# Hybrid layer: forgetting attention and RWKV-7 recurrence with output projection

A Trainium2 kernel in Tile, and a series of changes to it. Each change is traced through the code, then its result is given.

The kernel normalises the input into split-fp16 blocks `u` and projects them in four passes, a generator `fill` whose steps are issued between the hops of the RWKV recurrence. Pass 0 feeds the recurrence and the forget gates, and `forget` writes their running sums to `c_d`; passes 1 to 3 produce queries, keys, values and gates for the attention heads. Attention then walks `steps`, eight heads by `NT` rows of 128 queries: `scores` forms logits and the running maximum, `weights` takes the exponential and splits it into two fp16 halves in `hl`, a DMA transpose turns `hl` into `ht`, and `output` multiplies by the values. Both branches are projected with `w_out`, added to the residual and normalised. Tracked tile accesses order the engines and DMAs, and pool slots limit how far work runs ahead.

## The inputs

The reference program's inputs, by name, type and shape:

~~~text
x: float32 [1, 4096, 1024]
meta: float32 [16, 1024]
norm_w: float32 [1, 1024]
w_in: float32 [1, 1024, 4232]
b_f: float32 [1, 8]
mu_shift: float32 [1, 1664]
w0: float32 [1, 512]
w_up: float32 [1, 64, 512]
a0: float32 [1, 512]
a_up: float32 [1, 64, 512]
k_k: float32 [1, 512]
k_a: float32 [1, 512]
r_k: float32 [1, 8, 64]
gn_w: float32 [1, 512]
gn_b: float32 [1, 512]
w_out: float32 [1, 1024, 1024]
final_norm_w: float32 [1024]
~~~

## The kernel

This version passes the check below. Parts that the changes do not touch are left out, as marked.

~~~python
import math
from contextlib import ExitStack
import concourse.bass as bass
import concourse.tile as tile
from concourse import mybir
from concourse._compat import with_exitstack
F32 = mybir.dt.float32
F32R = mybir.dt.float32r
F16 = mybir.dt.float16
BF16 = mybir.dt.bfloat16
AF = mybir.ActivationFunctionType
ALU = mybir.AluOpType
PSUM = bass.MemoryType.PSUM
DRAM = bass.MemoryType.DRAM
P = 128
D = 1024
KT = D // P
N_META = 16
HD = 64
NB = 256
C = 32
KAPPA = math.exp(-0.5)
NORM_EPS = 1e-6
GN_EPS = 64e-5
D_FOX = 512
COL_Q, COL_K, COL_V, COL_FL, COL_ZF = 0, 512, 1024, 1536, 1544
COL_R = 2056
COL_ZR = COL_R + 3 * 512 + 128
NRG = 13
U_SCALE = 2.0 ** 10
W_SCALE = 2.0 ** 15
UNSCALE = 1.0 / (U_SCALE * W_SCALE)
QK_SCALE = 2.0 ** 10
PR = (300000, 290000, 295000, 100000, 3000, 97000, 100000, 3000)
NREST = 26
SEG = 1024
CH = 1024
NHL, NSP, NHT = 5, 7, 9
PE_SHARE, PE_LATE = 20, 33
HEADS = (4, 5, 0, 1, 2, 3, 6, 7)
FILL = 1.0
PASS_OF = (2, 2, 1, 3)
QM = 12
AHEAD = 4
RATE = 0.265
LEAD = 6
LAG = 6
PARTS = ((0, 0), (0, 1), (1, 0))
P_SHIFT = 15 * math.log(2.0)
class Ordered:
    def __init__(self, tc, eng):
        self.tc, self.eng, self.mode, self.last = tc, eng, None, None
        self.info = mybir.DependencyInfo(mybir.DependencyClass.NoSync, mybir.DependencyReason.DATA)
    def __getattr__(self, name):
        f = getattr(self.eng, name)
        if self.mode is None or name in ("dma_start", "dma_start_transpose"):
            return f
        def call(*args, **kw):
            r = f(*args, **kw)
            if self.mode == "note":
                self.last = r.ins
            elif self.last is not None:
                self.tc.add_manual_dep(r.ins, self.last.name, self.info, reason="order")
            return r
        return call
@with_exitstack
def hymba_kernel(ctx: ExitStack, tc, x, meta, norm_w, w_in, b_f, mu_shift, w0, w_up, a0, a_up,
                 k_k, k_a, r_k, gn_w, gn_b, w_out, final_norm_w, out, stop_after=None):
    nc = tc.nc
    SEQ = x.shape[0]
    T = SEQ + N_META
    NFULL = SEQ // NB
    NT = SEQ // P
    TP = SEQ + P
    G, SP = nc.gpsimd, nc.sync
    V, A, PE = (Ordered(tc, e) for e in (nc.vector, nc.scalar, nc.tensor))
    def order(mode):
        V.mode = A.mode = PE.mode = mode
    def mm(o, l, r, start=True, stop=True):
        PE.matmul(o, lhsT=l, rhs=r, start=start, stop=stop)
    def acc(o, pairs):
        n = o.shape[-1]
        for k, (l, r) in enumerate(pairs):
            mm(o, l, r, k == 0, k == 23)
            if k % QM == QM - 1 and (n == NB or k == 23):
                yield QM * n / NB * (1 if n == NB else 24 / QM) / 48
    def bc(ap, shape):
        return ap.to_broadcast(shape)
    const = ctx.enter_context(tc.tile_pool(name="const", bufs=1, side="left"))
    dram = ctx.enter_context(tc.tile_pool(name="dram", bufs=1, space=DRAM))
    NBLK = NFULL + 1
    u_d = [dram.tile([P, 2, KT, NB], F16, name=f"u_d{b}") for b in range(NBLK)]
    yr_d = dram.tile([4, P, TP], F32, name="yr_d")
    ident = const.tile([P, P], F32, name="ident")
# ... lines 95 to 97 left out
    tri = const.tile([P, P], F32, name="tri")
# ... lines 99 to 101 left out
    onesb = const.tile([P, 2], BF16, name="onesb")
    G.memset(onesb, 1.0)
    blk = const.tile([P, P], F32, name="blk")
# ... lines 105 to 107 left out
    epsv = const.tile([P, 2], F32, name="epsv")
    G.memset(epsv[:, 0:1], GN_EPS)
    G.memset(epsv[:, 1:2], P_SHIFT)
    half = const.tile([P, 2], F32, name="half")
# ... lines 112 to 115 left out
    nw = const.tile([P, KT], F32, name="nw")
    SP.dma_start(nw, norm_w[0].rearrange("(k p) -> p k", p=P))
    def prep_weights(pools, ranges, WU, n_out, nb_out=None, width=P, wu=None):
# ... lines 119 to 121 left out
        for (c0, ncol) in ranges:
            if pieces and sum(m for (_, m) in pieces[-1][1]) + ncol <= width:
                pieces[-1][1].append((c0, ncol))
            else:
                pieces.append((off, [(c0, ncol)]))
            off += ncol
        def load(off, cols):
            n = sum(m for (_, m) in cols)
            wst = wpool.tile([P, KT, width], F32, tag=f"wst{width}", name="wst", bufs=wb)
            a = 0
            for (c0, m) in cols:
                dq().dma_start(wst[:, :, a:a + m], w_in[0, :, c0:c0 + m].rearrange("(k p) n -> p k n", p=P))
                a += m
            return wst
        wst = load(*pieces[0])
        yield 2
        for ip, (off, cols) in enumerate(pieces):
            if WU is None:
                WU = wu()
            n = sum(m for (_, m) in cols)
            eng.tensor_tensor(out=wst[:, :, :n], in0=wst[:, :, :n],
                              in1=bc(nw.unsqueeze(2), [P, KT, n]), op=ALU.mult)
            A.activation(WU[:, 1, :, off:off + n].bitcast(BF16), wst[:, :, :n], AF.Square)
            yield 1
# ... lines 146 to 148 left out
            pss = wps.tile([P, 2], F32, tag=wtag, name="pss")
# ... lines 150 to 153 left out
            ss = wpool.tile([P, 2], F32, tag="ss", name="ss")
            sc = wpool.tile([P, 2], F32, tag="sc", name="sc")
# ... lines 156 to 161 left out
            no = n_out[:, g0:g0 + ng]
            G.tensor_tensor(out=sc[:, :ng], in0=ss[:, :ng], in1=bc(half[:, 0:1], [P, ng]), op=ALU.pow)
            G.tensor_tensor(out=no, in0=ss[:, :ng], in1=bc(half[:, 1:2], [P, ng]), op=ALU.pow)
            yield 1
            psb = wps.tile([P, 2, 256], F32, tag=wtag, name="psb")
            for g in range(ng):
                m = min(P, n - g * P)
                mm(psb[:, 0, g * P:g * P + m], bc(sc[:, g:g + 1], [P, P]), ident[:, :m])
                if nb_out is not None:
                    mm(psb[:, 1, g * P:g * P + m], bc(n_out[:, g0 + g:g0 + g + 1], [P, P]), ident[:, :m])
            V.scalar_tensor_tensor(out=wst[:, :, :n], in0=wst[:, :, :n], scalar=W_SCALE,
                                   in1=bc(psb[:, 0, :n].unsqueeze(1), [P, KT, n]),
                                   op0=ALU.mult, op1=ALU.mult)
            if nb_out is not None:
                V.tensor_copy(nb_out[:, off:off + n], psb[:, 1, :n])
            A.activation(WU[:, 0, :, off:off + n], wst[:, :, :n], AF.Copy)
            V.tensor_tensor(out=WU[:, 1, :, off:off + n], in0=wst[:, :, :n], in1=WU[:, 0, :, off:off + n],
                            op=ALU.subtract)
            if ip + 1 < len(pieces):
                wst = load(*pieces[ip + 1])
            yield 2
    blocks = [(b, b * NB, NB) for b in range(NFULL)] + [(NFULL, SEQ, N_META)]
    def h_rows(t0, n):
        res = []
        if t0 < N_META:
            k = min(n, N_META - t0)
            res.append((0, k, meta[t0:t0 + k, :]))
        a = max(t0, N_META)
        if a < t0 + n:
            res.append((a - t0, t0 + n - a, x[a - N_META:t0 + n - N_META, :]))
        return res
    NJ = NT + 1
    qk_d = [dram.tile([5, P, TP], F16, name=f"qk_d{p}") for p in range(4)]
    v_d = [dram.tile([TP, 2 * P], F16, name=f"v_d{p}") for p in range(4)]
    zf_d = [dram.tile([TP, P], F32, name=f"zf_d{p}") for p in range(4)]
    zr_d = dram.tile([4, P, TP], F32, name="zr_d")
    c_d = dram.tile([8, TP], F32, name="c_d")
    cs_d = [dram.tile([2, TP], F32, name=f"cs_d{p}") for p in range(4)]
    yf_d = dram.tile([SEQ, D_FOX], F32, name="yf_d")
    hp_d = dram.tile([SEQ, D], F32, name="hp_d")
    p_d = dram.tile([NRG, P, TP], F32, name="p_d")
    blk2h = const.tile([P, 2], F32, name="blk2h")
# ... lines 204 to 206 left out
    scs = const.tile([P, 4, 2, 2], F32, name="scs")
    ls = ctx.enter_context(ExitStack())
    wp1 = ls.enter_context(tc.tile_pool(name="wp1", bufs=4, side="left"))
    fi = ls.enter_context(tc.tile_pool(name="fi", bufs=2, side="left"))
    f1 = ls.enter_context(tc.tile_pool(name="f1", bufs=2, side="left"))
    ps_in = ctx.enter_context(tc.tile_pool(name="ps_in", bufs=2, space=PSUM, side="left"))
    with ExitStack() as rs:
        def rpool(name, bufs, **kw):
            return rs.enter_context(tc.tile_pool(name=name, bufs=bufs, side="right", **kw))
# ... lines 216 to 222 left out
        nR = wr.tile([P, 14], F32, name="nR")
        s1 = wr.tile([P, 14], F32, name="s1")
        s2 = wr.tile([P, 14], F32, name="s2")
        wunit = lambda pool: pool.tile([P, 2, KT, 256], F16, tag="w", name="wu")
        with ExitStack() as st0:
            xp = st0.enter_context(tc.tile_pool(name="xp", bufs=2, side="right"))
            wprep = st0.enter_context(tc.tile_pool(name="wprep", bufs=2, side="right"))
            xts = {}
            def load_x(bi):
                b, t0, n = blocks[bi]
                xts[bi] = []
                for s in range(-(-n // P)):
                    m = min(P, n - s * P)
                    xt = xp.tile([P, D], F32, tag="xt", name="xt", bufs=5)
                    if m < P:
                        V.memset(xt, 0.0)
                    for (o, k, src) in h_rows(t0 + s * P, m):
                        (A if bi < 2 else SP).dma_start(xt[o:o + k, :], src)
                    xts[bi].append(xt)
            def make_u(bi):
# ... lines 243 to 245 left out
                u = (fi if bi < 2 else xp).tile([P, 2, KT, NB], F16, tag="u", name="u")
                for s, xt in enumerate(xts.pop(bi)):
                    xs = xp.tile([P, 2, D], F16, tag="xs", name="xs")
                    ss = xp.tile([P, 1], F32, tag="xss", name="xss")
                    rst = xp.tile([P, 1], F32, tag="xrs", name="xrs")
# ... lines 251 to 264 left out
            muT = wr.tile([P, NRG], F32, name="muT")
            SP.dma_start(muT, mu_shift[0].rearrange("(g p) -> p g", p=P))
            wR = []
            def prep_R(j, q=A):
                n = min(256, NRG * P - j * 256)
                wR.append(wunit(wp1 if j < 3 else wp2))
                g = slice(2 * j, 2 * j + n // P)
                c0 = COL_R + 256 * j
                pools = (wprep, (ps_mm, "mm"), V if j == 0 else G, 2, lambda: q)
                ranges, width = ([(c0, P), (c0 + P, P)], P) if j == 0 else ([(c0, n)], 256)
                for _ in prep_weights(pools, ranges, wR[j], nR[:, g], width=width):
                    pass
                V.tensor_scalar(out=nR[:, g], in0=nR[:, g], scalar1=UNSCALE, scalar2=None, op0=ALU.mult)
                V.tensor_tensor(out=s2[:, g], in0=nR[:, g], in1=muT[:, g], op=ALU.mult)
                V.tensor_tensor(out=s1[:, g], in0=nR[:, g], in1=s2[:, g], op=ALU.subtract)
# ... lines 280 to 290 left out
            def pvec(ap, nm):
                t = wr.tile([P, 4], F32, name=nm)
                SP.dma_start(t, ap.rearrange("(g p) -> p g", p=P))
                return t
# ... lines 295 to 301 left out
            ka1 = wr.tile([P, 4], F32, name="ka1")
            ka2 = wr.tile([P, 4], F32, name="ka2")
            G.tensor_scalar(out=ka1, in0=kaT, scalar1=0.5, scalar2=None, op0=ALU.mult)
            G.tensor_scalar(out=ka2, in0=kaT, scalar1=-0.5, scalar2=1.0, op0=ALU.mult, op1=ALU.add)
            wup = wr.tile([65, 512], F32, name="wup")
            SP.dma_start(wup[0:64, :], w_up[0])
            SP.dma_start(wup[64:65, :], w0)
            aup = wr.tile([P, 512], F32, name="aup")
            SP.dma_start(aup[64:128, :], a_up[0])
            mtri = wr.tile([P, P], F32, name="mtri")
# ... lines 312 to 316 left out
            mask = wr.tile([P, 64], F32, name="mask")
# ... lines 318 to 326 left out
            xinit = wr.tile([P, 8, C], BF16, name="xinit")
# ... lines 328 to 332 left out
            WF = wr.tile([P, 2, KT, 8], F16, name="WF")
            nfl = wr.tile([P, 1], F32, name="nfl")
            nflb = wr.tile([P, 8], F32, name="nflb")
            lf = wr.tile([P, NJ, 8], F32, name="lf")
            V.memset(lf, 0.0)
            bfb = wr.tile([P, 8], F32, name="bfb")
# ... lines 339 to 351 left out
        S = tmpp.tile([P, 4, HD], F32, tag="S", name="S0", bufs=3)
        V.memset(S, 0.0)
        def load_u(bi):
            b, t0, n = blocks[bi]
            if n < NB:
                return u_tail
            if u_first:
                return u_first.pop(0)
            u = fi.tile([P, 2, KT, NB], F16, tag="u", name="fu")
            fq.dma_start(u, u_d[b])
            return u
        u_tail = fi.tile([P, 2, KT, C], F16, name="u_tail", bufs=1)
# ... lines 364 to 367 left out
        def in_proj(bi, u, j):
# ... lines 369 to 371 left out
            ps = ps_in.tile([P, 2, NB], F32, tag="in", name="ps_in")
            prt = fi.tile([P, 2, NB], F32, tag="prt", name="prt")
# ... lines 374 to 383 left out
            if n == NB:
                cars[j] = prj.tile([P, 2], F32, tag=f"car{j}", name="car")
# ... lines 386 to 388 left out
        def qk_weights(p, w, pool):
            n = f1.tile([P, 2], F32, tag="n", name="fn")
            yield from prep_weights(wpools, [(COL_Q + p * P, P), (COL_K + p * P, P)], None, n,
                                    wu=lambda: w.setdefault("wqk", wunit(pool)))
            g = f1.tile([P, 1], F32, tag="g", name="fg")
            V.tensor_tensor(out=g, in0=n[:, 0:1], in1=n[:, 1:2], op=ALU.mult)
            V.tensor_scalar(out=g, in0=g, scalar1=HD ** -0.5, scalar2=None, op0=ALU.mult)
            psg = ps_in.tile([P, 4], F32, tag="in", name="psg")
            mm(psg[:, 0:1], blk, g)
            mm(psg[:, 1:3], bc(g, [P, P]), blk2h)
            gs = f1.tile([P, 4], F32, tag="gs", name="gs")
            V.tensor_scalar(out=gs[:, 0:3], in0=psg[:, 0:3], scalar1=1e-8, scalar2=None, op0=ALU.max)
            sq = fi.tile([P, 1], F32, tag="sqs", name="sqs", bufs=4)
# ... lines 402 to 409 left out
        def vz_weights(p, w, pool):
            n = f1.tile([P, 2], F32, tag="n", name="fn")
            nb = fi.tile([P, 2 * P], F32, tag="nb", name="fnb", bufs=3)
            yield from prep_weights(wpools, [(COL_V + p * P, P), (COL_ZF + p * P, P)], None, n, nb,
                                    wu=lambda: w.setdefault("wvz", wunit(pool)))
            V.tensor_scalar(out=nb[:, 0:P], in0=nb[:, 0:P], scalar1=0.5 / QK_SCALE, scalar2=None, op0=ALU.mult)
            V.tensor_scalar(out=nb[:, P:], in0=nb[:, P:], scalar1=UNSCALE, scalar2=None, op0=ALU.mult)
            w.update(nb=nb)
        def qk_block(p, w, bi, u):
            b, t0, n = blocks[bi]
            wqk = w["wqk"]
            ps = ps_in.tile([P, 2, NB], F32, tag="in", name="ps_qk")
            qk = fi.tile([P, 5, NB], F16, tag="qk", name="qk")
# ... lines 423 to 432 left out
        def vz_block(p, w, bi, u):
# ... lines 434 to 437 left out
            ps = ps_in.tile([P, 2, 2 * P], F32, tag="in", name="ps_vz")
# ... lines 439 to 441 left out
            vt = fi.tile([P, 2, 2, 2, HD], F16, tag="vt", name="vt")
# ... lines 443 to 459 left out
        def fl_block(bi, u):
            b, t0, n = blocks[bi]
            ns = -(-n // P)
            m = min(n, P)
            psf = ps_in.tile([P, 2, 8], F32, tag="in", name="psf")
            for s in range(ns):
                yield from acc(psf[:m, s], [(u[:, h, kt, s * P:s * P + m], WF[:, ww, kt])
                                            for kt in range(KT) for (h, ww) in PARTS])
            V.tensor_tensor(out=lf[:m, 2 * b:2 * b + ns], in0=psf[:m, :ns],
                            in1=bc(nflb[:m].unsqueeze(1), [m, ns, 8]), op=ALU.mult)
        def t1k():
            return fi.tile([P, 256], F32, tag="t1k", name="t1k", bufs=2)
        zn = fi.tile([P, 4], F32, name="zn", bufs=1)
        def gate_weights(j, w, pool):
            yield from prep_weights(wpools, [(COL_ZR + 256 * j, P), (COL_ZR + 256 * j + P, P)], None,
                                    zn[:, 2 * j:2 * j + 2], wu=lambda: w.setdefault("wz", wunit(pool)))
            V.tensor_scalar(out=zn[:, 2 * j:2 * j + 2], in0=zn[:, 2 * j:2 * j + 2], scalar1=0.5 * UNSCALE,
                            scalar2=None, op0=ALU.mult)
        def gate_block(w, j, bi, u):
            b, t0, n = blocks[bi]
            ps = ps_in.tile([P, 2, NB], F32, tag="in", name="ps_zr")
            zt = fi.tile([P, 2, NB], F32, tag="prt", name="zt2")
            th = fi.tile([P, 2, NB], F32, tag="prt", name="th2")
# ... lines 483 to 491 left out
        def forget():
            for ja in range(0, NJ, 9):
                nj = min(9, NJ - ja)
                N = nj * 8
                t3 = t1k()
                e, s, s2_ = (t3[:, i * N:(i + 1) * N] for i in range(3))
                xl = lf[:, ja:ja + nj]
                xx = xl.rearrange("p j h -> p (j h)")
                V.tensor_tensor(out=xl, in0=xl, in1=bc(bfb.unsqueeze(1), [P, nj, 8]), op=ALU.add)
                V.scalar_tensor_tensor(out=e, in0=xx, scalar=-1.0, in1=xx, op0=ALU.mult, op1=ALU.max)
                A.activation(e, e, AF.Exp, scale=-1.0)
                acc = e
                V.tensor_scalar(out=s, in0=e, scalar1=2.0, scalar2=None, op0=ALU.add)
                V.reciprocal(s, s)
                V.tensor_tensor(out=s, in0=s, in1=e, op=ALU.mult)
                V.tensor_tensor(out=s2_, in0=s, in1=s, op=ALU.mult)
                V.tensor_scalar(out=acc, in0=s2_, scalar1=2.0 / 15, scalar2=2.0 / 13, op0=ALU.mult, op1=ALU.add)
                for dd in (11, 9, 7, 5, 3, 1):
                    V.tensor_tensor(out=acc, in0=acc, in1=s2_, op=ALU.mult)
                    V.tensor_scalar(out=acc, in0=acc, scalar1=2.0 / dd, scalar2=None, op0=ALU.add)
                V.tensor_tensor(out=acc, in0=acc, in1=s, op=ALU.mult)
                V.scalar_tensor_tensor(out=xx, in0=xx, scalar=0.0, in1=acc,
                                       op0=ALU.min, op1=ALU.subtract)
                yield 1
            last = f1.tile([8, 2], F32, tag="rowl", name="rowl")
            V.memset(last, 0.0)
            for j0 in range(0, NJ, 2):
                k = min(2, NJ - j0)
                psc = ps_in.tile([8, 2, P], F32, tag="in", name="fpsc")
                for j in range(k):
                    mm(psc[:, j], lf[:, j0 + j], tri)
                row = t1k()[:8]
                for j in range(k):
                    V.tensor_scalar(out=row[:, j * P:(j + 1) * P], in0=psc[:, j],
                                    scalar1=last[:, 0:1] if j == 0 else row[:, j * P - 1:j * P],
                                    scalar2=None, op0=ALU.add)
                last = f1.tile([8, 2], F32, tag="rowl", name="rowl")
                V.tensor_copy(last[:, 0:1], row[:, k * P - 1:k * P])
                SP.dma_start(c_d[:, j0 * P:(j0 + k) * P], row[:, :k * P])
                yield 1
        def scaled_sums(p):
            ct = fi.tile([P, 5 * NB // 2], F32, tag="qk", name="ct")[:, :2 * NJ].rearrange("p (h j) -> p h j", h=2)
            fq.dma_start(ct, c_d[2 * p:2 * p + 2].rearrange("h (q j) -> q h j", q=P))
            G.tensor_tensor(out=ct, in0=ct, in1=bc(scs[:, p, 1].unsqueeze(2), [P, 2, NJ]), op=ALU.mult)
            fq.dma_start(cs_d[p].rearrange("h (q j) -> q h j", q=P), ct)
        wd = [{} for _ in range(6)]
        unit = lambda f, *a: lambda bi, u: f(*a, bi, u)
        pair_units = lambda p: [unit(qk_block, p, wd[p]), unit(vz_block, p, wd[p])]
        passes = [
# ... lines 541 to 543 left out
            pair_units(3) + [unit(gate_block, wd[4 + j], j) for j in range(2)]]
        prep = [((1, 0), (-1, 0), qk_weights(2, wd[2], wp1)), ((1, 1), (0, 0), vz_weights(2, wd[2], wp1)),
                ((2, 0), (0, 1), qk_weights(0, wd[0], wp1)), ((2, 1), (0, 2), vz_weights(0, wd[0], wp1)),
                ((2, 2), (1, 0), qk_weights(1, wd[1], wp1)), ((2, 3), (1, 1), vz_weights(1, wd[1], wp1)),
                ((3, 0), (2, 0), qk_weights(3, wd[3], wp1)), ((3, 1), (2, 1), vz_weights(3, wd[3], wp1)),
                ((3, 2), (2, 2), gate_weights(0, wd[4], wp1)), ((3, 3), (2, 3), gate_weights(1, wd[5], wp1))]
        prep = [[*x, 0] for x in prep]
        ended = (-1, 0)
        done = [0] * 4
        def step():
            while prep and (prep[0][1] <= ended or prep[0][3] < 1):
                what = next(prep[0][2], None)
                if what is not None:
                    prep[0][3] += 1
                    return what
                prep.pop(0)
            return 0
        beside_ = []
        def run_pass(i):
            nonlocal ended, fq
            if i >= 2:
                fq = G
            for ip, ph in enumerate(phases):
                us = [load_u(bi) for bi in ph]
                for j, f in enumerate(passes[i]):
                    while prep and prep[0][0] <= (i, j):
                        if step():
                            yield 0.3 if i >= 2 else 0.05
                    for bi, u in zip(ph, us):
                        yield from f(bi, u)
                        if beside_ and next(beside_[0], None) is None:
                            beside_.pop()
                        if i > 0 or ip >= 4:
                            if step() == 1 and i >= 2:
                                step()
                    if ip == len(phases) - 1:
                        ended = (i, j)
                done[i] += len(ph)
                if i > 0 and ip == (len(phases) - 2 if i == 1 else 1):
                    for p in range(4):
                        if PASS_OF[p] == i:
                            scaled_sums(p)
            if i == 0:
                beside_.append(forget())
        def projections():
            for i in range(4):
                yield from run_pass(i)
        fill = projections()
        with tc.high_priority(offset=PR[7]):
            while done[0] < min(LEAD, NBLK):
                next(fill)
        def rwkv_pre(st):
            pr, ns, t0 = st["pr"], st["ns"], st["t0"]
# ... lines 597 to 601 left out
            v3 = lambda ap: ap.rearrange("p g (c t) -> p (g c) t", t=C)
            B4 = lambda t4: bc(t4.unsqueeze(2), [P, 4, ns])
            tw = tmpp.tile([65, P], F32, tag="tw", name="tw")
            V.memset(tw[64:65, :], 1.0)
            A.activation(tw[0:64, :ns], pr[0:64, 12, sl], AF.Tanh)
            psw = ps_mm.tile([P, 512], F32, tag="mm", name="psw")
            mm(psw[:ns], tw[:, :ns], wup)
            yield
            thw = tmpp.tile([P, 512], F32, tag="t1", name="thw")
            A.activation(thw[:ns], psw[:ns], AF.Tanh, scale=0.5)
            V.tensor_scalar(out=thw[:ns], in0=thw[:ns], scalar1=1.0, scalar2=None, op0=ALU.add)
            psc = ps_mm.tile([P, 4, P], F32, tag="mm", name="psc")
# ... lines 614 to 616 left out
            Pt = tmpp.tile([P, 4, 4, C + 1], F32, tag="Pt", name="Pt")
# ... lines 618 to 620 left out
            PC = big.tile([P, 4, nch], F32, tag="PC", name="PC")
            V.tensor_copy(PC, Pt[:, :, :, C])
            iP = tmpp.tile([P, 4, ns], F32, tag="iP", name="iP")
            A.activation(iP, psc[:, :, :ns], AF.Exp, scale=-1.0)
            psa = ps_mm.tile([P, 4, P], F32, tag="mm", name="psa")
# ... lines 626 to 628 left out
            tha = tmpp.tile([P, 4, ns], F32, tag="tha", name="tha")
            for g in range(4):
                A.activation(tha[:, g], psa[:, g, :ns], AF.Tanh, scale=0.5, bias=a0T[:, g:g + 1])
            kk0 = tmpp.tile([P, 4, ns], F32, tag="kk0", name="kk0")
            V.tensor_tensor(out=kk0, in0=Kk, in1=B4(kkT), op=ALU.mult)
            t1 = tmpp.tile([P, 4, ns], F32, tag="t1", name="t1")
            A.activation(t1, kk0, AF.Square)
            pss = ps_mm.tile([P, 8], F32, tag="mm", name="psk")
# ... lines 637 to 639 left out
            rn2 = tmpp.tile([P, 8], F32, tag="rn2", name="rn2")
            V.tensor_scalar(out=rn2[:ns], in0=pss[:ns], scalar1=2.0, scalar2=2e-12, op0=ALU.mult, op1=ALU.add)
            V.reciprocal(rn2[:ns], rn2[:ns])
            psr = ps_mm.tile([P, 4, P], F32, tag="mm", name="psr")
# ... lines 644 to 650 left out
            AR = big.tile([P, 4, 4, 2, C], F32, tag="AR", name="AR")[:, :, :nch]
            BK = tmpp.tile([P, 4, 4, 2, C], F32, tag="BK", name="BK")[:, :, :nch]
# ... lines 653 to 665 left out
            SC = big.tile([P, 4, 4, 2 * C], F32, tag="SC", name="SC")
            AB = tmpp.tile([P, 4, 4, C], F32, tag="t1", name="AB")
            for c0 in range(0, nch, 2):
                w = min(2, nch - c0)
                psx = ps_sx.tile([P, 2, 4, 64], F32, tag="sx", name="psx")
# ... lines 671 to 686 left out
            a_d = dram.tile([nh, C, C], F32, name="a_d", tag="a_d", bufs=3)
            x_d = dram.tile([nh, C, C], F32, name="x_d", tag="x_d", bufs=3)
# ... lines 689 to 691 left out
            Am = tmpp.tile([P, C * C], F32, tag="Am", name="Am")
# ... lines 693 to 696 left out
            X = tmpp.tile([P, 8, C], F32, tag="X", name="X", bufs=2)
            tm = tmpp.tile([P, 8, C], F32, tag="tm", name="tm")
# ... lines 699 to 706 left out
            XT = big.tile([P, 4, 4, C], F32, tag="XT", name="XT")
# ... lines 708 to 712 left out
        def rwkv_pre2(st):
# ... lines 714 to 717 left out
            psv = ps_mm.tile([P, 4, P], F32, tag="mm", name="psv")
            for g in range(4):
                PE.transpose(psv[:ns, g], Vv[:, g], ident)
            VT = tmpp.tile([P, 2, 4, HD], F32, tag="iP", name="VT")
            A.activation(VT[:ns].rearrange("p a g d -> p g a d"),
                         psv[:ns].rearrange("p g (a d) -> p g a d", d=HD), AF.Copy)
            UV = big.tile([P, 4, 4, HD], F32, tag="UV", name="UV", bufs=2)
            v_dr = dram.tile([P, 2, 4 * HD], F32, name="v_dr", tag="v_dr", bufs=3)
# ... lines 726 to 735 left out
            BT = big.tile([P, 4, 4, HD], F32, tag="BT", name="BT", bufs=2)
            for c0 in range(0, nch, 2):
                w = min(2, nch - c0)
                pst = ps_sx.tile([P, 4, 2, HD], F32, tag="sx", name="pst")
# ... lines 740 to 749 left out
            psbo = ps_mm.tile([P, 4, P], F32, tag="mm", name="psbo")
            mm(psbo[:, :, :ns], blk, tha)
            bon = big.tile([P, 4, ns], F32, tag="bon", name="bon", bufs=3)
# ... lines 753 to 755 left out
        def rwkv_chain(st):
            nonlocal S
            XT, BT, UV, PC, SC, AR = (st[k] for k in ("XT", "BT", "UV", "PC", "SC", "AR"))
            st["Y"] = Y = tmpp.tile([P, 4, 2, HD], F32, tag="Y", name="Y", bufs=2)
            for c in range(st["nch"]):
                spc = tmpp.tile([P, 4, HD], F32, tag="spc", name="spc")
                V.tensor_tensor(out=spc, in0=S, in1=bc(PC[:, :, c:c + 1], [P, 4, HD]), op=ALU.mult)
                psz = ps_chz.tile([P, 2, 4, HD], F32, tag="chz", name="psz")
# ... lines 764 to 772 left out
                Z = tmpp.tile([P, 4, HD], F32, tag="Z", name="Z", bufs=2)
# ... lines 774 to 776 left out
                psu = ps_ch.tile([P, 4, HD], F32, tag="ch", name="psu")
# ... lines 778 to 784 left out
                pso = ps_ch.tile([P, 4, HD], F32, tag="ch", name="pso")
# ... lines 786 to 789 left out
                Sn = tmpp.tile([P, 4, HD], F32, tag="S", name="S", bufs=3)
                V.tensor_tensor(out=Sn, in0=pso, in1=spc, op=ALU.add)
                S = Sn
# ... lines 793 to 801 left out
        def rwkv_post(st):
# ... lines 803 to 806 left out
            mu = tmpp.tile([P, 8], F32, tag="gmu", name="gmu")
            va = tmpp.tile([P, 8], F32, tag="gva", name="gva")
# ... lines 809 to 812 left out
            sq = tmpp.tile([P, 8, HD], F32, tag="kk0", name="sqd")
# ... lines 814 to 819 left out
            psd = ps_mm.tile([P, 4, P], F32, tag="mm", name="psd")
# ... lines 821 to 823 left out
            Yt = tmpp.tile([P, 4, ns], F32, tag="kk0", name="Yt")
# ... lines 825 to 832 left out
        def load_p(k):
            if k < len(subs):
                while done[0] <= k * P // NB:
                    next(fill)
                t0, ns = subs[k]
                pr = prj.tile([P, NRG, P], F32, tag="pr", name="pr")
                SP.dma_start(pr[:, :, :ns], p_d[:, :, t0:t0 + ns].rearrange("g p t -> p g t"))
                sts[k] = dict(pr=pr, ns=ns, t0=t0)
        def beside(k):
            load_p(k + 3)
            if k + 2 < len(subs):
                yield from rwkv_pre(sts[k + 2])
            if k > 0:
                yield from rwkv_post(sts.pop(k - 1))
            if k + 2 < len(subs):
                yield from rwkv_pre2(sts[k + 2])
        load_p(0)
        credit = 0
        for k in range(-2, len(subs)):
# ... lines 852 to 859 left out
            for hop in range(hops):
                order("note")
                with tc.high_priority(offset=PR[0]):
                    next(chain)
                order("behind")
                with tc.high_priority(offset=PR[1]):
                    for _ in range(-(-NREST // 12) if hop < hops - 1 else 99):
                        if next(rest, 0) == 0:
                            break
                credit += RATE
                with tc.high_priority(offset=PR[6]):
                    while credit > 0:
                        credit -= next(fill, 99)
        order(None)
        while done[0] < NBLK:
            next(fill)
        for _ in rwkv_post(sts.pop(len(subs) - 1)):
            pass
    if stop_after == "R":
        with tc.tile_pool(name="dbg", bufs=2) as dbg:
            for g in range(4):
                for i in range(0, T, 512):
                    w = min(512, T - i)
                    t = dbg.tile([P, 512], F32, name="dbgt")
                    SP.dma_start(t[:, :w], yr_d[g, :, i:i + w])
                    SP.dma_start(out[g, :, i:i + w], t[:, :w])
        return
    with ExitStack() as fs:
        def apool(name, bufs, **kw):
            return fs.enter_context(tc.tile_pool(name=name, bufs=bufs, side="right", **kw))
        DQ = A
        NCH = SEQ // CH
# ... lines 892 to 896 left out
        identb = fw.tile([P, P], BF16, name="identb")
        V.tensor_copy(identb, ident)
        dmask = fw.tile([P, P], BF16, name="dmask")
# ... lines 900 to 902 left out
        def projected(p, t):
            nonlocal spent
            while done[PASS_OF[p]] * NB < min(t, SEQ + 1):
                spent += next(late)
        def head_load(h, c):
            p, hp = divmod(h, 2)
            q0 = 64 * hp
            ta = c * CH
            n = CH if c < NCH - 1 else T - ta
            projected(p, ta + n)
            Kt = kv.tile([P, CH + N_META], F16, tag="K", name="K")
            for a in range(2):
                DQ.dma_start(Kt[64 * a:64 * a + 64, :n], qk_d[p][3 + a, q0:q0 + 64, ta:ta + n])
            cb = kv.tile([P, CH + N_META], F32, tag="cb", name="cb")
            DQ.dma_start(cb[:, :n], bc(cs_d[p][hp:hp + 1, ta:ta + n], [P, n]))
            Vt = kv.tile([P, CH // P + 1, P], F16, tag="V", name="Vt")
            DQ.dma_start(Vt[:, :CH // P], v_d[p][ta:ta + CH, hp * P:hp * P + P].rearrange("(j t) e -> t j e", t=P))
            if n > CH:
                DQ.dma_start(Vt[:N_META, CH // P], v_d[p][SEQ:T, hp * P:hp * P + P])
            return Kt, Vt, cb
        def chunk(x):
            c = min(x // CH, NCH - 1)
            return c, x - c * CH
        npe, spent = 0, 0
        steps = [(hx, i) for hx in range(8) for i in range(NT)]
# ... lines 928 to 933 left out
        def fetch(x, i):
            for (xx, ii) in ((x, i), (x, min(i + (5 if i > 8 else 4), NT - 1)), (min(x + (i + 6) // NT, 7), (i + 6) % NT)):
                for c in range(need(ii) + 1):
                    if c not in heads[HEADS[xx]]:
                        heads[HEADS[xx]][c] = head_load(HEADS[xx], c)
        def load_q(n):
            if n >= len(steps) or n in qz:
                return
            hx, i = steps[n]
            h = HEADS[hx]
# ... lines 944 to 947 left out
            Q = at.tile([P, 2, 4 * P], F16, tag="Q", name="Q")
            for a in range(2):
                DQ.dma_start(Q[64 * a:64 * a + 64], qk_d[p][a:a + 2, q0:q0 + 64, t0:t0 + 4 * P].rearrange("v p t -> p v t"))
            Zt = at.tile([P, 4, HD], F32, tag="Z", name="Zt", bufs=3)
            DQ.dma_start(Zt, zf_d[p][t0:t0 + 4 * P, q0:q0 + 64].rearrange("(s t) e -> t s e", t=P))
            qz[n] = Q, Zt
        def scores(n, sg):
# ... lines 955 to 958 left out
            if sg == 0:
# ... lines 960 to 964 left out
                mt = at.tile([P, 8], F32, tag="mt", name="mt", bufs=4)
# ... lines 966 to 968 left out
            W = width_of(i)
            qs = slice((i % 4) * P, (i % 4) * P + P)
            a, b = sg * SEG, min(sg * SEG + SEG, W)
            sp = at.tile([P, SEG], F32, tag="sp", name="sp", bufs=NSP)
            r["sps"].append(sp)
            c, o = chunk(a)
            o = a - o
            ps = ps_q.tile([P, SEG], F32, tag="q", name="ps_q")
            for a2 in range(a, b, 512):
                b2 = min(a2 + 512, b)
                dg = max(a2, min(b2, W - P))
                for v in range(2):
                    mm(ps[:, a2 - a:b2 - a], Q[:, v, qs], head[c][0][:, a2 - o:b2 - o], v == 0, v == 1 and dg == b2)
                if dg < b2:
                    mm(ps[:, dg - a:b2 - a], identb, dmask[:, dg - W + P:b2 - W + P], False, True)
            V.tensor_tensor_reduce(out=sp[:, :b - a], in0=ps[:, :b - a], in1=head[c][2][:, a - o:b - o],
                                   scale=scs[:, p, 0, hp:hp + 1],
                                   scalar=(-3e38 if sg == 0 else mt[:, sg - 1:sg]),
                                   op0=ALU.add, op1=ALU.max, accum_out=mt[:, sg:sg + 1])
            if b == W:
                r["nm"] = nm = at.tile([P, 8], F32, tag="nm", name="nm", bufs=12)
                V.tensor_scalar(out=nm[:, 0:1], in0=mt[:, sg:sg + 1], scalar1=-1.0, scalar2=P_SHIFT,
                                op0=ALU.mult, op1=ALU.add)
        def weights(n, sg):
            nonlocal npe
            r = rows[n]
            W = width_of(steps[n][1])
            nn = min(SEG, W - sg * SEG)
            nt = -(-nn // P)
            sp, nm = r["sps"][sg], r["nm"]
            A.activation(sp[:, :nn], sp[:, :nn], AF.Exp, bias=nm[:, 0:1], accum_out=nm[:, 1 + sg:2 + sg])
            ht = at.tile([P, 2 * SEG // P, P], F16, tag="ht", name="ht", bufs=NHT)[:, :2 * nt]
            r["hts"].append(ht)
            if nn == SEG:
                npe += PE_SHARE if steps[n][0] < 5 else PE_LATE
                if npe >= 100:
                    npe -= 100
                    later.append((sp, ht, nt))
                    return
            hl = at.tile([P, 2 * SEG], F16, tag="hl", name="hl", bufs=NHL)[:, :2 * nt * P]
            hl3 = hl.rearrange("p (a k) -> p a k", a=2)
            if nn % P:
                G.memset(hl3[:, :, nn:], 0.0)
            A.activation(hl3[:, 0, :nn], sp[:, :nn], AF.Copy)
            G.tensor_tensor(out=hl3[:, 1, :nn], in0=sp[:, :nn], in1=hl3[:, 0, :nn], op=ALU.subtract)
            SP.dma_start_transpose(out=ht, in_=hl)
        later = []
        def transposes():
            sp, ht, nt = later.pop(0)
            pt = ps_q.tile([P, nt, P], F32, tag="q", name="ps_w")
            PE.mode = "behind"
            for j in range(nt):
                PE.transpose(pt[:, j], sp[:, j * P:(j + 1) * P], ident)
                PE.mode = None
            A.activation(ht[:, :nt], pt, AF.Copy)
            V.tensor_tensor(out=ht[:, nt:], in0=pt, in1=ht[:, :nt], op=ALU.subtract)
        def output(n, sg):
# ... lines 1026 to 1028 left out
            W = width_of(i)
            nn = min(SEG, W - sg * SEG)
            nt = -(-nn // P)
            if sg == 0:
                r["pso"] = ps_o.tile([P, P], F32, tag="o", name="ps_o")
            pso, ht = r["pso"], r["hts"][sg]
            PE.mode = "behind"
            for j in range(nt):
                k = min(P, nn - j * P)
                jt = sg * SEG // P + j
                c, o = chunk(sg * SEG + j * P)
                Vj = heads[h][c][1][:, o // P]
                mm(pso, ht[:k, j], Vj[:k], jt == 0, False)
                PE.mode = None
                mm(pso[:, 0:HD], ht[:k, nt + j], Vj[:k, 0:HD], False, jt * P + k == W)
            if sg * SEG + nn < W:
                return
            nm = r["nm"]
            ns = len(r["sps"])
            if ns > 1:
                V.tensor_reduce(out=nm[:, 1:2], in_=nm[:, 1:1 + ns], axis=mybir.AxisListType.X, op=ALU.add)
            V.reciprocal(nm[:, 7:8], nm[:, 1:2])
            o1 = at.tile([P, HD], F32, tag="o1", name="o1", bufs=2)
            A.activation(o1, pso[:, HD:], AF.Copy)
            V.tensor_tensor(out=o1, in0=pso[:, 0:HD], in1=o1, op=ALU.add)
            if i % 4 == 0:
                yos[n] = at.tile([P, 4, HD], F32, tag="yo", name="yo")
# ... lines 1056 to 1058 left out
            if hx == 7:
                DQ.dma_start(yf_d[i * P:(i + 1) * P, h * HD:h * HD + HD], yo[:, i % 4])
            elif i % 4 == 3:
                DQ.dma_start(yf_d[(i - 3) * P:(i + 1) * P, h * HD:(h + 1) * HD]
                             .rearrange("(s t) e -> t s e", t=P), yo)
            del rows[n]
        def out_weights(ow, op, k0, res):
            res += [ow.tile([P, 4, D], F32R, name="OH"), ow.tile([P, 4, D], F32R, name="OL")]
            wts = {}
            for k in range(5):
                if k < 4:
                    wts[k] = op.tile([P, D], F32, tag="xt", name="wt")
                    DQ.dma_start(wts[k], w_out[0, (k0 + k) * P:(k0 + k + 1) * P, :])
                if k > 0:
                    wt = wts.pop(k - 1)
                    A.activation(res[0][:, k - 1], wt, AF.Copy)
                    V.tensor_tensor(out=res[1][:, k - 1], in0=wt, in1=res[0][:, k - 1].bitcast(F32), op=ALU.subtract)
                yield 0.2
        def split(op, y):
            yH = op.tile([P, 4, P], F32R, tag="yH", name="yH")
            yL = op.tile([P, 4, P], F32R, tag="yL", name="yL")
            A.activation(yH, y, AF.Copy)
            V.tensor_tensor(out=yL, in0=y, in1=yH.bitcast(F32), op=ALU.subtract)
            return yH, yL
        def out_proj(OW, ys, xt):
            yH, yL = ys
            for c in range(2):
                psp = ps_in.tile([P, 512], F32, tag="in", name="ps_p")
                cs = slice(c * 512, (c + 1) * 512)
                k = 0
                for kt in range(4):
                    for (yy, ww) in ((yH, 0), (yH, 1), (yL, 0)):
                        mm(psp, yy[:, kt], OW[ww][:, kt, cs], k == 0, k == 11)
                        k += 1
                V.tensor_tensor(out=xt[:, cs], in0=psp, in1=xt[:, cs], op=ALU.add)
        def rwkv_out(op, OW):
            for i in range(NT):
                t0 = N_META + i * P
                yr = op.tile([P, 4, P], F32, tag="yr", name="yr")
                zr = op.tile([P, 4, P], F32, tag="zr", name="zr")
                DQ.dma_start(yr, yr_d[:, :, t0:t0 + P].rearrange("g p t -> p g t"))
                DQ.dma_start(zr, zr_d[:, :, t0:t0 + P].rearrange("g p t -> p g t"))
                xt = op.tile([P, D], F32, tag="xt", name="oxt")
# ... lines 1102 to 1106 left out
        def filler():
            yield from fill
            ls.close()
            with ExitStack() as os_:
                ow = os_.enter_context(tc.tile_pool(name="ow", bufs=1, side="left"))
                op = os_.enter_context(tc.tile_pool(name="op", bufs=2, side="left"))
                OW = []
                yield from out_weights(ow, op, 4, OW)
                for _ in rwkv_out(op, OW):
                    yield 1.0
# ... lines 1117 to 1157 left out
        ow = fs.enter_context(tc.tile_pool(name="owf", bufs=1, side="left"))
        op = fs.enter_context(tc.tile_pool(name="opf", bufs=2, side="left"))
        OW = []
        loads = out_weights(ow, op, 0, OW)
        fnw = op.tile([P, D], F32, name="fnw", bufs=1)
        DQ.dma_start(fnw, bc(final_norm_w.unsqueeze(0), [P, D]))
        def out_prep(i):
            yf = op.tile([P, D_FOX], F32, tag="yf", name="yf")
            DQ.dma_start(yf, yf_d[i * P:(i + 1) * P])
            xt = op.tile([P, D], F32, tag="xt", name="oxt")
            DQ.dma_start(xt, hp_d[i * P:(i + 1) * P])
            pst = ps_in.tile([P, 4, P], F32, tag="in", name="ps_t")
            for g in range(4):
                PE.transpose(pst[:, g], yf[:, g * P:(g + 1) * P], ident)
            return split(op, pst), xt
        def out_rows(i, ys, xt):
            out_proj(OW, ys, xt)
            ss = op.tile([P, 2], F32, tag="ss", name="oss")
            sq = op.tile([P, D], BF16, tag="sq", name="osq", bufs=1)
            A.activation(sq, xt, AF.Square, scale=2.0 ** -5, accum_out=ss[:, 0:1])
            V.tensor_scalar(out=ss[:, 0:1], in0=ss[:, 0:1], scalar1=NORM_EPS, scalar2=None, op0=ALU.add)
            G.tensor_tensor(out=ss[:, 1:2], in0=ss[:, 0:1], in1=half[:, 0:1], op=ALU.pow)
            V.scalar_tensor_tensor(out=xt, in0=xt, scalar=ss[:, 1:2], in1=fnw, op0=ALU.mult, op1=ALU.mult)
            DQ.dma_start(out[i * P:(i + 1) * P], xt)
        ready, row = None, 0
        def output_rows(n):
            nonlocal ready, row
            while row < n:
                nxt = out_prep(row)
                if ready is not None:
                    out_rows(row - 1, *ready)
                ready = nxt
                row += 1
# ... lines 1191 to 1198 left out
_INS = ['x', 'meta', 'norm_w', 'w_in', 'b_f', 'mu_shift', 'w0', 'w_up', 'a0', 'a_up', 'k_k', 'k_a', 'r_k',
        'gn_w', 'gn_b', 'w_out', 'final_norm_w']
def kernel(**inputs):
# ... lines 1202 to 1208 left out
    for name in _INS:
# ... lines 1210 to 1213 left out
        args.append(nc.dram_tensor(f"in_{name}_dram", a.shape, _mybir.dt.from_np(a.dtype), kind="ExternalInput").ap())
    shape = arrays["in_x_dram"].shape
    args.append(nc.dram_tensor("out_0_dram", shape, _mybir.dt.from_np(_np.dtype("float32")), kind="ExternalOutput").ap())
# ... lines 1217 to 1221 left out
~~~

## The check

Each version is built for the chip and then run in the instruction-level simulator with its race detector on. The run must end, and the outputs must be finite and agree with the reference within bounds. A version can fail by a data race (a PSUM bank conflict among them), a semaphore race, a deadlock, NaN or inf, wrong values, a read of memory that it has not written, or a refusal by the build. The simulator fills memory that was never written with NaN and refuses most reads of bytes that still belong to an earlier tile. Tile gives a tile its slot at its first write; tiles of one tag take their slots in the order in which the code first writes them, while other ready work may be reordered; a deadlock over slots is found when the kernel is built.

## Change 1, to the kernel above

~~~diff
--- before.py
+++ after.py
@@ -579,12 +579,8 @@
                     if ip == len(phases) - 1:
                         ended = (i, j)
                 done[i] += len(ph)
-                if i > 0 and ip == (len(phases) - 2 if i == 1 else 1):
-                    for p in range(4):
-                        if PASS_OF[p] == i:
-                            scaled_sums(p)
             if i == 0:
-                beside_.append(forget())
+                yield from forget()
         def projections():
             for i in range(4):
                 yield from run_pass(i)
@@ -914,7 +910,9 @@
             for a in range(2):
                 DQ.dma_start(Kt[64 * a:64 * a + 64, :n], qk_d[p][3 + a, q0:q0 + 64, ta:ta + n])
             cb = kv.tile([P, CH + N_META], F32, tag="cb", name="cb")
-            DQ.dma_start(cb[:, :n], bc(cs_d[p][hp:hp + 1, ta:ta + n], [P, n]))
+            DQ.dma_start(cb[:, :n], bc(c_d[h:h + 1, ta:ta + n], [P, n]))
+            V.tensor_scalar(out=cb[:, :n], in0=cb[:, :n], scalar1=scs[:, p, 1, hp:hp + 1], scalar2=None,
+                            op0=ALU.mult)
             Vt = kv.tile([P, CH // P + 1, P], F16, tag="V", name="Vt")
             DQ.dma_start(Vt[:, :CH // P], v_d[p][ta:ta + CH, hp * P:hp * P + P].rearrange("(j t) e -> t j e", t=P))
             if n > CH:
@@ -923,7 +921,7 @@
         def chunk(x):
             c = min(x // CH, NCH - 1)
             return c, x - c * CH
-        npe, spent = 0, 0
+        nseg, npe, spent = 0, 0, 0
         steps = [(hx, i) for hx in range(8) for i in range(NT)]
         rows = {}
         width_of = lambda i: N_META + P * (i + 1)
~~~

The change removes the `scaled_sums` calls, runs `forget()` to its end when pass 0 finishes, and has `head_load` read `c_d` directly and scale `cb` in place by `scs`. Two things are to be checked: whether every `c_d` column that `head_load` reads is written by `forget` earlier in the code, and whether `scs[:, p, 1, hp:hp+1]` holds head `h`'s factor on all partitions when `cb` is scaled.

`NJ` is `NT + 1` and `TP` is `SEQ + P`, so `NJ * P` equals `TP`. The second loop of `forget` steps `j0` by 2 and stores `c_d[:, j0 * P:(j0 + k) * P]` with `k = min(2, NJ - j0)`, which covers all `TP` columns of the 8 rows. `head_load` reads no further than `T = SEQ + 16`. `yield from forget()` stands inside `run_pass(0)`, and `projected` first pulls until `done[PASS_OF[p]]` is at least 4. `PASS_OF` holds only 1, 2 and 3, so every `c_d` store precedes the read in the code, and the tracked dependency orders the DMAs.

`scaled_sums` spread each head's positions over partitions `q` and multiplied by `scs[:, p, 1]`, so each head's entry there is one value on all 128 partitions. Its source agrees: `mm(psg[:, 1:3], bc(g, [P, P]), blk2h)` has identical stationary columns. With `p, hp = divmod(h, 2)`, the slice is head `h`'s factor. `qk_weights(p)` is drained at (1, 0), (2, 0), (2, 2) or (3, 0), before that pass raises `done`. The scaling covers exactly the loaded `cb[:, :n]`.

Verdict: it passes the check.

Result: the version passed the check.

## Change 2, to the kernel above

~~~diff
--- before.py
+++ after.py
@@ -923,7 +923,7 @@
         def chunk(x):
             c = min(x // CH, NCH - 1)
             return c, x - c * CH
-        npe, spent = 0, 0
+        npe, nhl, spent = 0, 0, 0
         steps = [(hx, i) for hx in range(8) for i in range(NT)]
         rows = {}
         width_of = lambda i: N_META + P * (i + 1)
@@ -990,7 +990,7 @@
                 V.tensor_scalar(out=nm[:, 0:1], in0=mt[:, sg:sg + 1], scalar1=-1.0, scalar2=P_SHIFT,
                                 op0=ALU.mult, op1=ALU.add)
         def weights(n, sg):
-            nonlocal npe
+            nonlocal npe, nhl
             r = rows[n]
             W = width_of(steps[n][1])
             nn = min(SEG, W - sg * SEG)
@@ -1007,7 +1007,8 @@
                     return
             hl = at.tile([P, 2 * SEG], F16, tag="hl", name="hl", bufs=NHL)[:, :2 * nt * P]
             hl3 = hl.rearrange("p (a k) -> p a k", a=2)
-            if nn % P:
+            if nhl < NHL:
+                nhl += 1
                 G.memset(hl3[:, :, nn:], 0.0)
             A.activation(hl3[:, 0, :nn], sp[:, :nn], AF.Copy)
             G.tensor_tensor(out=hl3[:, 1, :nn], in0=sp[:, :nn], in1=hl3[:, 0, :nn], op=ALU.subtract)
~~~

The change replaces the `nn % P` test before the `G.memset` of `hl3`'s tail with a counter `nhl`, so that only the first `NHL` tiles `hl` are padded. Two things are to be checked: whether every byte of `hl` that `SP.dma_start_transpose` reads has been written in that same tile, and whether `hl3[:, :, nn:]` is non-empty for each of the first `NHL` tiles.

`hl` is sliced to `2 * nt * P` columns, and `SP.dma_start_transpose(out=ht, in_=hl)` reads them all. The `A.activation` and the `G.tensor_tensor` write columns below `nn` in each half, so the memset is the tail's only writer. `width_of(i)` is 16 + 128 * (i + 1) and `SEG` is 8 * 128, so each row's last segment has `nn % P` equal to 16 and a tail of 112 columns per half. It is shorter than `SEG` and never returns through `later`, so all 8 * `NT` rows make such a tile, against 5 memsets.

In the order of `steps`, rows 0 to 4 have widths 144 to 656, one ragged segment each. Their five slices are non-empty, and they bring `nhl` to 5.

Row 5 has width 784; its one segment has `nn` 784 and `nt` 7. Columns 0–783 and 896–1679 are written, while the transpose reads 0–1791, and columns 1680–1791 lie beyond the 1536 columns of the widest earlier `hl` tile. The rest still belongs to earlier tiles, and the simulator refuses that read. A chip would be unharmed, because for the last `j` `output` uses only rows `:k` of `ht`, with `k` 16.

Verdict: it reads memory that it has not written, or goes out of bounds.

Result: the version read memory that it had not written, or went out of bounds.

~~~text
RuntimeError: Attempt to read data for sbuf tensor hl_26645 (id: 1993) accessed memory that's potentially conflicting with
  - BT_24074 (line 736, id: 1777)
  - BT_24730 (line 736, id: 1828)
~~~

## Change 3, to the kernel above

This one passes the check and is taken as given; later changes start from it.

~~~diff
--- before.py
+++ after.py
@@ -923,7 +923,7 @@
         def chunk(x):
             c = min(x // CH, NCH - 1)
             return c, x - c * CH
-        npe, spent = 0, 0
+        npe, nhl, spent = 0, 0, 0
         steps = [(hx, i) for hx in range(8) for i in range(NT)]
         rows = {}
         width_of = lambda i: N_META + P * (i + 1)
@@ -990,7 +990,7 @@
                 V.tensor_scalar(out=nm[:, 0:1], in0=mt[:, sg:sg + 1], scalar1=-1.0, scalar2=P_SHIFT,
                                 op0=ALU.mult, op1=ALU.add)
         def weights(n, sg):
-            nonlocal npe
+            nonlocal npe, nhl
             r = rows[n]
             W = width_of(steps[n][1])
             nn = min(SEG, W - sg * SEG)
~~~

## Change 4, on top of change 3

~~~diff
--- before.py
+++ after.py
@@ -134,7 +134,7 @@
                 a += m
             return wst
         wst = load(*pieces[0])
-        yield 2
+        yield 1
         for ip, (off, cols) in enumerate(pieces):
             if WU is None:
                 WU = wu()
@@ -179,7 +179,7 @@
                             op=ALU.subtract)
             if ip + 1 < len(pieces):
                 wst = load(*pieces[ip + 1])
-            yield 2
+            yield 1
     blocks = [(b, b * NB, NB) for b in range(NFULL)] + [(NFULL, SEQ, N_META)]
     def h_rows(t0, n):
         res = []
@@ -552,12 +552,11 @@
         done = [0] * 4
         def step():
             while prep and (prep[0][1] <= ended or prep[0][3] < 1):
-                what = next(prep[0][2], None)
-                if what is not None:
+                if next(prep[0][2], None) is not None:
                     prep[0][3] += 1
-                    return what
+                    return True
                 prep.pop(0)
-            return 0
+            return False
         beside_ = []
         def run_pass(i):
             nonlocal ended, fq
@@ -574,8 +573,7 @@
                         if beside_ and next(beside_[0], None) is None:
                             beside_.pop()
                         if i > 0 or ip >= 4:
-                            if step() == 1 and i >= 2:
-                                step()
+                            step()
                     if ip == len(phases) - 1:
                         ended = (i, j)
                 done[i] += len(ph)
@@ -1007,7 +1005,8 @@
                     return
             hl = at.tile([P, 2 * SEG], F16, tag="hl", name="hl", bufs=NHL)[:, :2 * nt * P]
             hl3 = hl.rearrange("p (a k) -> p a k", a=2)
-            if nn % P:
+            if nhl < NHL:
+                nhl += 1
                 G.memset(hl3[:, :, nn:], 0.0)
             A.activation(hl3[:, 0, :nn], sp[:, :nn], AF.Copy)
             G.tensor_tensor(out=hl3[:, 1, :nn], in0=sp[:, :nn], in1=hl3[:, 0, :nn], op=ALU.subtract)
~~~

The change makes `prep_weights` yield 1 throughout, makes `step` return a boolean and run once per unit, and pads `hl` only for the first `NHL` tiles instead of whenever `nn % P` is nonzero. Two things are to be checked: whether each `prep` entry still completes before the unit that uses its weights, and whether `SP.dma_start_transpose` reads only bytes written in the current `hl` tile.

`prep[0][3] += 1` still counts one per yield, so the gate `prep[0][3] < 1` still admits only the first load early. The loop `while prep and prep[0][0] <= (i, j):` calls `step` until every due entry is popped. Its gate is open by then: the last entry, due at (3, 3), needs `ended` at (2, 3), which the final phase of pass 2 sets. The yielded values no longer select a second `step`, which only moves work towards that loop. The weights are complete before their units.

`SP.dma_start_transpose(out=ht, in_=hl)` reads `2 * nt * P` columns, and the two writes after the memset stop at `nn` in each half. Row widths are 144, 272, 400 and so on, always 16 above a multiple of 128, so each row ends in a segment with 112 unwritten columns per half.

Rows 0 to 4 of the first head use up the 5 memsets. Row 5, width 784, has `nn` 784 and `nt` 7: columns 784–895 and 1680–1791 are read but belong to earlier tiles, which the simulator refuses. On a chip `ht[:k, j]` leaves them unused.

Verdict: it reads memory that it has not written, or goes out of bounds.

Result: the version read memory that it had not written, or went out of bounds.

~~~text
RuntimeError: Attempt to read data for sbuf tensor hl_26596 (id: 1990) accessed memory that's potentially conflicting with
  - BT_24074 (line 734, id: 1777)
  - BT_24730 (line 734, id: 1828)
~~~
